# A change to a kernel

A Trainium2 kernel in raw Bass. Each change is traced through the code before it is run; then its result is given, and at the end why.

## The inputs

From the reference program:

~~~python
D_MODEL = 1024
BATCH = 1
SEQ = 512
DEPTH = 1
CTX_LEN = 256
GRID_W = 64
EPS = 1e-6
N_ATTN_HEADS = 8
ATTN_DH = 64
ATTN_DV = 2 * ATTN_DH
ATTN_QK_DIM = N_ATTN_HEADS * 2 * ATTN_DH
ATTN_V_DIM = N_ATTN_HEADS * ATTN_DV
ATTN_SCALE = ATTN_DH ** -0.5
ATTN_QBLOCK = 128
ROPE_THETA = 10000.0
ROPE_AXIS_DIM = ATTN_DH // 2
D_SSD = D_MODEL
SSD_HEADDIM = 64
SSD_HEADS = D_SSD // SSD_HEADDIM
SSD_GROUPS = 4
SSD_HPG = SSD_HEADS // SSD_GROUPS
SSD_STATE = 128
SSD_CONV_W = 3
SSD_CHUNK = 64
XBC_DIM = D_SSD + 2 * SSD_GROUPS * SSD_STATE
IN_SPLITS = (ATTN_QK_DIM, 2 * ATTN_QK_DIM, 2 * ATTN_QK_DIM + ATTN_V_DIM, 2 * ATTN_QK_DIM + ATTN_V_DIM + D_SSD, 2 * ATTN_QK_DIM + ATTN_V_DIM + D_SSD + XBC_DIM, 2 * ATTN_QK_DIM + ATTN_V_DIM + D_SSD + XBC_DIM + 2 * SSD_HEADS)
IN_COLS = IN_SPLITS[-1] + 2 * D_MODEL
N_EXPERTS = 64
EXPERT_FF = 256
SHARED_FF = 256
TOP_K = 8
N_EXPERT_GROUPS = 8
TOPK_GROUPS = 4
ROUTED_SCALE = 2.5
MOE_BLOCK = 128
DEPTH_2 = 2
N_MIXERS = 2
def setup_inputs(seed=0):
    out = dict(first_inputs(seed))
    for name, value in second_inputs(seed + 1).items():
        if name != "x":
            out[name + "_2"] = value
    return out
def setup_inputs(seed=0):
    import zlib
    import numpy as np
    out = dict(_drawn_inputs(seed))
    spreads = {}
    factors = {'lam_k2': 2.834,
     'd_skip': 2.707,
     'attn_norm_2': 2.748,
     'ffn_norm_2': 2.686,
     'a_q_norm_2': 8.0,
     'a_k_norm_2': 8.0,
     'b_gate_bias_f_2': 4.282,
     'b_gate_bias_b_2': 3.745,
     'b_out_norm_2': 6.084}
    for name, (base, spread) in spreads.items():
        noise = np.random.default_rng([zlib.crc32(name.encode()), seed]).standard_normal(out[name].shape)
        drawn = base * np.exp(spread * noise) if base else spread * noise
        out[name] = jnp.asarray(drawn.astype(out[name].dtype))
    for name, factor in factors.items():
        out[name] = (out[name] * factor).astype(out[name].dtype)
    return out
~~~

## The kernel

This version passes the check below. Parts that the changes do not touch are left out, as marked.

~~~python
from contextlib import ExitStack
import concourse.bass as bass
from concourse import mybir
from concourse.alu_op_type import AluOpType as ALU
ACT = mybir.ActivationFunctionType
AX = mybir.AxisListType
F32 = mybir.dt.float32
F32R = mybir.dt.float32r
BF16 = mybir.dt.bfloat16
I32 = mybir.dt.int32
U32 = mybir.dt.uint32
P = 128
D = 1024
KT = D // P
# ... lines 15 to 22 left out
E_N, E_F = 64, 256
MAXBLK = T * 8 // P + E_N
# ... lines 25 to 30 left out
ARENA = 40960
CHW = 2048
CH_ADA = 0
CH_QKV = CH_ADA + 2 * D // 256
CH_MOD = CH_QKV + 12
CH_XBC = CH_MOD + 4 * D // 256
CH_Z = CH_XBC + 8
CH_MERGE = CH_Z + 4
CH_OUT = CH_MERGE + 16
CH_SH = CH_OUT + 4
CH_DIL = CH_SH + 3
CH_DILO = CH_DIL + 36
CH_FF0 = CH_DILO + 4
CH_GLA = CH_FF0 + 33
CH_GLAR = CH_GLA + 8
# ... lines 46 to 52 stand in the diff
def _cols():
    at = 0
    for name, n in [("cc", 16), ("b_ada", 48), ("g_pre_mix", 8), ("g_post_mix", 8), ("g_pre_ffn", 8),
                    ("g_post_ffn", 8), ("g_subln", 1), ("conv_w", 48), ("conv_b", 16), ("d_skip", 8),
                    ("g_ssd", 8), ("attn_norm", 16), ("ffn_norm", 16), ("a_q_norm", 3), ("a_k_norm", 3),
                    ("b_out_norm", 8), ("lam", 256), ("dt_bias", 32), ("a_log", 32), ("router_bias", 64)]:
        VEC[name] = (at, n)
        at += n
    return at
NVEC = _cols()
CONSTS = ["ident", "ones", "rot", "pair", "triu", "tril", "triu_strict", "gtriu", "gtril"]
BLOCK1_SEMS = (
    "mod", "mod_turned", "ada_rows", "ada_turned", "ada_silu", "lam_exp", "lam_dots", "da_bias", "da_diff", "da_exp", "da_head", "da_ln", "da_max", "da_norm", "da_recip", "da_rstd",
    "da_scores", "da_sq", "da_ss", "da_turn", "da_turned", "da_values", "dt_abs", "dt_diff", "dt_ln",
    "dt_raw", "dt_sums", "dta", "qk_cos", "qk_out", "qk_raw", "qk_rot", "qk_sin", "ssd_btok", "ssd_bturn",
# ... lines 68 to 79 left out
def two_blocks(nc, wstream, x_t, ctx_t, vecs, consts, rope_t, gmask_t, dmask_t, iota_t, w_dt, w_router,
               we_gu, we_down, w_z, w_gate_fb, xs, ys, x_saved, out_t, dbg, stop):
    ctx = ExitStack()
    with ctx:
# ... lines 84 to 86 left out
        def sem(name):
            if name in BLOCK2_SEMS:
                name = BLOCK1_SEMS[BLOCK2_SEMS.index(name)]
            if name not in made:
                made[name] = ctx.enter_context(nc.semaphore(name))
            return made[name]
        ring_at = (nc.sbuf_base + 31) // 32 * 32
        ring = sb("ring", [P, NSLOT, CHW])
        ring_r = [nc.alloc_sbuf_tensor_at(f"ring_r{i}", [P, CHW], F32R, offset=ring_at + 4 * CHW * i)
                  for i in range(NSLOT)]
        arena_at = (nc.sbuf_base + 31) // 32 * 32
        arena = sb("arena", [P, ARENA])
        arena_r = [nc.alloc_sbuf_tensor_at(f"arena_r{i}", [P, CHW], F32R, offset=arena_at + 4 * CHW * i)
                   for i in range(ARENA // CHW)]
# ... lines 101 to 106 left out
        wrt = sb("wrt", [P, KT, E_N])
# ... lines 108 to 116 left out
        def view(at, *dims):
# ... lines 118 to 120 left out
            ap = arena[:, at:at + n]
# ... lines 122 to 125 left out
            return ap
        def rounded(at, n):
            assert at % CHW + n <= CHW
            return arena_r[at // CHW][:, at % CHW:at % CHW + n]
        def rounded_rows(at, rows):
            return [rounded(at + T * i, T) for i in range(rows)]
        def split(ap, *dims):
            if len(dims) == 2:
                return ap.rearrange("p (a b) -> p a b", b=dims[1])
            return ap.rearrange("p (a b c) -> p a b c", b=dims[1], c=dims[2])
        def v(name, a=0, n=None):
            at, m = VEC[name]
            return vec[:, at + a:at + a + (m if n is None else n)]
        C = {name: cst[:, i, :] for i, name in enumerate(CONSTS)}
        XT = view(0, KT, T)
# ... lines 141 to 147 stand in the diff
            def __init__(self, eng, name):
                self.eng, self.sem, self.n = eng, sem(name), 0
            def __call__(self, ins):
                ins.then_inc(self.sem, 1)
                self.n += 1
                self.eng.wait_ge(self.sem, self.n)
        def arrived(pe, c):
            pe.wait_ge(sem(f"slot{c % NSLOT}_full"), 16 * (c // NSLOT + 1))
        def wtile(c, k, j, n=P):
            return ring[:, c % NSLOT, k * 256 + j * P:k * 256 + j * P + n]
        def chunk_done(ins):
            ins.then_inc(sem("chunk_done"), 1)
        def load_exp_ln(act):
            act.preload_act_table_set("natural_log_exp_and_others")
        def run_of(c):
            return max(first for first in RUNS if first <= c)
        def whalf(c, part):
            first = run_of(c)
            if first in LO_APART:
                return rounded(WHL + (c - first) % 2 * 2 * CHW + part * CHW, CHW)
            return ring_r[c % NSLOT][:, :] if part else rounded(HI_AT[first][(c - first) % 2], CHW)
        def chunk_hi(act, c):
            arrived(act, c)
            if c - 2 >= run_of(c):
                act.wait_ge(sem("chunk_done"), c - 1)
            act.activation(whalf(c, 0), ring[:, c % NSLOT, :], ACT.Copy).then_inc(sem("chunk_hi"), 1)
        def chunk_lo(pool, c):
            pool.wait_ge(sem("chunk_hi"), SPLIT.index(c) + 1)
            pool.tensor_tensor(whalf(c, 1), ring[:, c % NSLOT, :], whalf(c, 0).bitcast(F32),
                               ALU.subtract).then_inc(sem("chunk_lo"), 1)
        def halves_ready(pe, c):
            pe.wait_ge(sem("chunk_lo"), SPLIT.index(c) + 1)
        def product(pe, out, c, at, rhs, start, stop, n=P):
            hi, lo = (whalf(c, part)[:, at:at + n] for part in range(2))
            pe.matmul(out, hi, rhs[0], start=start, stop=False)
            pe.matmul(out, hi, rhs[1], start=False, stop=False)
            return pe.matmul(out, lo, rhs[0], start=False, stop=stop)
        NLOAD = 9
        def ada_sync(sp):
            for dst, src in ((vec[:, :], vecs), (cst[:, :, :], consts), (XT, x_t), (view(R, KT, TC), ctx_t),
# ... lines 188 to 190 left out
                sp.dma_start(dst, src).then_inc(sem("loaded"), 16)
        def ada_scalar(act):
# ... lines 193 to 196 left out
            act.wait_ge(sem("chunk_done"), CH_ADA + 8)
            act.activation(ADA_OUT, ADA_ROWS, ACT.Copy).then_inc(sem("ada_rows"), 1)
        ADA_ROWS, ADA_OUT = pf[0:2, 0:2 * D], HT.rearrange("p a b -> p (a b)")[0:2, 0:2 * D]
        def ada_tensor(pe):
            pe.wait_ge(sem("ada_silu"), 1)
            for n in range(8):
                c = CH_ADA + n
                arrived(pe, c)
                for k in range(KT):
                    mm = pe.matmul(ADA_ROWS[:, n * 256:n * 256 + 256], cs[:, k, :], wtile(c, k, 0, 256),
                                   start=(k == 0), stop=(k == KT - 1))
                chunk_done(mm)
# ... lines 209 to 213 left out
        def ada_vector(dve):
# ... lines 215 to 222 left out
            link(dve.tensor_tensor(small[:, 4:5], small[:, 3:4], small[:, 2:3], ALU.subtract))
# ... lines 224 to 239 left out
        phases.append(dict(scalar=ada_scalar, tensor=ada_tensor, vector=ada_vector))
# ... lines 241 to 243 left out
        def norm(src, n, dst=None, scale=None, shift=None, residual=None, halves=None):
# ... lines 245 to 251 left out
            def scalar(act):
                load_exp_ln(act)
                for k in range(KT):
                    if k >= 2:
                        act.wait_ge(sem("norm_summed"), 8 * m + k - 1)
                    act.activation(sq[k % 2], src[:, k, :], ACT.Square).then_inc(sem("norm_sq"), 1)
# ... lines 258 to 261 left out
                if halves is not None:
                    for k in range(KT):
                        act.wait_ge(sem("norm_scaled"), 8 * m + k + 1)
                        act.activation(halves[0][k], tmp[k % 2], ACT.Copy).then_inc(sem("norm_out"), 1)
                elif dst is not None:
                    for k in range(KT):
                        act.wait_ge(sem("norm_scaled"), 8 * m + k + 1)
                        if shift is None:
                            act.activation(dst[:, k, :], tmp[k % 2], ACT.Copy).then_inc(sem("norm_out"), 1)
# ... lines 271 to 281 left out
            def vector(dve):
                def low(k):
                    dve.wait_ge(sem("norm_out"), 8 * m + k + 1)
                    dve.tensor_tensor(halves[1][k], tmp[k % 2], halves[0][k].bitcast(F32),
                                      ALU.subtract).then_inc(sem("norm_lo"), 1)
                dve.wait_ge(sem("norm_rstd"), m + 1)
                if halves is not None:
                    for k in range(KT):
# ... lines 290 to 292 left out
                        dve.scalar_tensor_tensor(tmp[k % 2], src[:, k, :], scale(k), rs, ALU.mult,
# ... lines 294 to 297 left out
                for k in range(KT):
                    if dst is not None:
                        if k >= 2:
                            dve.wait_ge(sem("norm_out"), 8 * m + k - 1)
                        if shift is None:
                            dve.scalar_tensor_tensor(tmp[k % 2], src[:, k, :], scale(k), rs, ALU.mult,
                                                     ALU.mult).then_inc(sem("norm_scaled"), 1)
                        else:
                            dve.tensor_tensor(tmp[k % 2], src[:, k, :], rs, ALU.mult).then_inc(sem("norm_scaled"), 1)
                    else:
                        dve.scalar_tensor_tensor(tmp[k % 2], src[:, k, :], scale(k), rs, ALU.mult,
# ... lines 309 to 311 left out
            phases.append(dict(scalar=scalar, tensor=tensor, vector=vector))
        HC = view(R, KT, TC)
        norm(XT, T, HT, lambda k: gain[:, A1 + k:A1 + k + 1], lambda k: mod[:, k, 0:1])
        norm(HC, TC, HC, lambda k: gain[:, A1 + 8 + k:A1 + 9 + k], lambda k: mod[:, k, 1:2])
        O1 = view(R + 2048, H1, T)
# ... lines 317 to 320 left out
        def acc(n):
            return pf[:, (n % 2) * 1536:(n % 2) * 1536 + 1536]
        def qkv_tensor(pe):
# ... lines 324 to 331 left out
            for ch in range(12):
                c = CH_QKV + ch
                a = acc(ch)
                arrived(pe, c)
                if ch >= 2:
                    pe.wait_ge(sem("qk_raw"), ch - 1)
                if ch < 8:
                    for j in range(2):
                        for k in range(KT):
                            mm = pe.matmul(a[:, j * 512:j * 512 + 512], wtile(c, k, j), HT[:, k, :],
                                           start=(k == 0), stop=(k == KT - 1))
                        if ch >= 4:
                            for k in range(KT):
                                mm = pe.matmul(a[:, 1024 + j * 256:1280 + j * 256], wtile(c, k, j), HC[:, k, :],
                                               start=(k == 0), stop=(k == KT - 1))
                else:
                    for t in range(AT):
                        for k in range(KT):
                            lhs = HC[:, k, t * P:t * P + P] if t < 2 else HT[:, k, (t - 2) * P:(t - 1) * P]
                            mm = pe.matmul(a[:, t * 256:t * 256 + 256], lhs, wtile(c, k, 0, 256),
                                           start=(k == 0), stop=(k == KT - 1))
                chunk_done(mm)
                if 1 <= ch < 9:
                    rotate(ch - 1)
        def qkv_scalar(act):
            for ch in range(12):
                a = acc(ch)
                act.wait_ge(sem("chunk_done"), CH_QKV + ch + 1)
                if ch < 8:
# ... lines 361 to 363 left out
                    if ch >= 4:
                        act.activation(K[:, 2 * (ch - 4):2 * (ch - 4) + 2, 0:TC], split(a[:, 1024:1536], 2, 256),
                                       ACT.Copy)
                    act.activation(view(W0 + (ch % 2) * 1024, 1024), a[:, 0:1024], ACT.Copy).then_inc(sem("qk_raw"), 1)
                else:
                    act.activation(V[:, :, (ch - 8) * 256:(ch - 7) * 256], split(a, AT, 256),
                                   ACT.Copy).then_inc(sem("qk_raw"), 1)
# ... lines 371 to 389 left out
        phases.append(dict(tensor=qkv_tensor, scalar=qkv_scalar, gpsimd=qkv_gpsimd, vector=qkv_vector))
# ... lines 391 to 398 left out
        def da_tensor(pe):
# ... lines 400 to 410 left out
            def turn(n):
# ... lines 412 to 415 left out
                if j == 0:
                    arrived(pe, c)
                for k in range(KT):
                    mm = pe.matmul(MOD_ROW, cs[:, k, :], wtile(c, k, j), start=(k == 0), stop=(k == KT - 1))
                if j == 1:
                    chunk_done(mm)
# ... lines 422 to 449 left out
        def da_vector(dve):
# ... lines 451 to 468 left out
            def head(h):
                dve.wait_ge(sem("da_rstd"), h + 1)
                dve.scalar_tensor_tensor(O1[:, h, :], bank(6), small[:, 6:7], view(SQ + 512, 512), ALU.mult,
# ... lines 472 to 481 left out
        def da_scalar(act):
            def turned(n):
# ... lines 484 to 487 left out
                act.activation(MOD_OUT, MOD_ROW, ACT.Copy)
                act.activation(wT(h)[:, :, qt * P:qt * P + P], split(bank(4, TA), AT, P),
                               ACT.Copy).then_inc(sem("da_turned"), 1)
# ... lines 491 to 518 left out
        NFILL = 8
        def fill(pool, buf, i):
            src = rope[:, :, :].rearrange("p a b -> p (a b)").unsqueeze(1).to_broadcast([P, NFILL, D])
            pool.dma_start(buf[i * NFILL * P:(i + 1) * NFILL * P, :].rearrange("(b p) d -> p b d", p=P),
                           src).then_inc(sem("filled"), 16)
        def fill_gpsimd(pool):
            for i in range(MAXBLK // NFILL):
                pool.wait_ge(sem("da_exp"), 4 * i + 1)
                fill(pool, xs, i)
        phases.append(dict(tensor=da_tensor, scalar=da_scalar, vector=da_vector, gpsimd=fill_gpsimd))
        XBC = view(R + 6144, 16, TA)
        Y = view(R + 18432, KT, T)
        SEGS = ((0, TC, 1024), (TC, T, 0))
        def xbc_tensor(pe):
            for t in range(AT):
                for k in range(KT):
                    lhs = HC[:, k, t * P:t * P + P] if t < 2 else HT[:, k, (t - 2) * P:(t - 1) * P]
                    mm = pe.matmul(bank(6, 32, t * 32), lhs, wdt[:, k, :], start=(k == 0), stop=(k == KT - 1))
            mm.then_inc(sem("dt_raw"), 1)
            for ch in range(8):
                c = CH_XBC + ch
                a = acc(ch)
                arrived(pe, c)
                if ch >= 2:
                    pe.wait_ge(sem("xbc_taps"), ch - 1)
                for j in range(2):
                    for k in range(KT):
                        pe.matmul(a[:, j * 512:j * 512 + 512], wtile(c, k, j), HT[:, k, :],
                                  start=(k == 0), stop=(k == KT - 1))
                    for k in range(KT):
                        mm = pe.matmul(a[:, 1024 + j * 256:1280 + j * 256], wtile(c, k, j), HC[:, k, :],
                                       start=(k == 0), stop=(k == KT - 1))
                chunk_done(mm)
        def part(a, j, base, n, lo, hi):
            at = base + j * n
            return a[:, at + lo:at + hi]
        def xbc_scalar(act):
# ... lines 556 to 559 left out
            for ch in range(8):
                act.wait_ge(sem("chunk_done"), CH_XBC + ch + 1)
                for j in range(2):
                    m = 2 * ch + j
                    for first, n, base in SEGS:
                        ins = act.activation(XBC[:, m, first:first + n], part(acc(ch), j, base, n, 0, n), ACT.Identity,
# ... lines 566 to 570 left out
        def xbc_vector(dve):
            link = Link(dve, "xbc_link")
            for ch in range(8):
                dve.wait_ge(sem("xbc_mid"), ch + 1)
                for lo, tap in ((0, 0), (1, 32)):
                    for j in range(2):
                        m = 2 * ch + j
                        for first, n, base in SEGS:
                            o = XBC[:, m, first + 1 - lo:first + n - lo]
                            ins = dve.scalar_tensor_tensor(o, part(acc(ch), j, base, n, lo, n - 1 + lo),
# ... lines 581 to 585 left out
        assert MAXBLK // NFILL == 2 * AT
# ... lines 587 to 594 left out
        def dt_vector(dve):
# ... lines 596 to 602 left out
            for d in range(2):
                ins = dve.scalar_tensor_tensor(DT[:, d], tmp[:, :, 16 * d:16 * d + 16], 0.0,
                                               view(S0 + 576, AT, 32)[:, :, 16 * d:16 * d + 16], ALU.max, ALU.add)
            link(ins)
            for d in range(2):
                ins = dve.scalar_tensor_tensor(
# ... lines 609 to 613 left out
            dve.tensor_tensor(flat(TOEND), bank(7, 192), flat(ACOL), ALU.subtract).then_inc(sem("dt_diff"), 1)
            dve.wait_ge(sem("xbc_silu"), 4)
            for j in range(KT):
                dve.tensor_scalar(Y[:, j, :], XBC[:, j, TC:TA], v("d_skip", j, 1), None, ALU.mult)
# ... lines 618 to 641 left out
        phases.append(dict(tensor=xbc_all_tensor, scalar=xbc_all_scalar, vector=xbc_all_vector))
# ... lines 643 to 698 left out
        def ssd_vector(dve):
# ... lines 700 to 705 left out
            for n, (d, t) in enumerate(STEPS):
                if n < NCTX:
                    xdt(n, d, t)
                if n >= NCTX:
# ... lines 710 to 714 left out
                    for q, hs in enumerate(halves):
                        dve.wait_ge(sem("ssd_rows"), 2 * m + q + 1)
                        dve.wait_ge(sem("ssd_erow"), 2 * m + q + 1)
                        dve.tensor_tensor(DM[:, hs, :], split(bank(4 + 2 * q, 1024), 8, P),
                                          ACOL[:, d, t, hs].unsqueeze(2).to_broadcast([P, 8, P]),
                                          ALU.subtract).then_inc(sem("ssd_sub"), 1)
# ... lines 721 to 731 left out
                    y = Y[:, :, (t - 2) * P:(t - 1) * P]
# ... lines 733 to 741 left out
        def ssd_scalar(act):
            for n, (d, t) in enumerate(STEPS):
# ... lines 744 to 746 left out
                act.activation(BTOK, bank(2), ACT.Copy).then_inc(sem("ssd_btok"), 1)
# ... lines 748 to 781 left out
        phases.append(dict(tensor=ssd_tensor, vector=ssd_vector, scalar=ssd_scalar, gpsimd=ssd_gpsimd))
# ... lines 783 to 785 left out
        def z_tensor(pe):
# ... lines 787 to 793 left out
            for g in range(4):
                c = CH_Z + g
                arrived(pe, c)
                if g >= 2:
                    pe.wait_ge(sem("z_silu"), g - 1)
                for j in range(2):
                    for k in range(KT):
                        mm = pe.matmul(acc(g)[:, j * 512:j * 512 + 512], wtile(c, k, j), HT[:, k, :],
                                       start=(k == 0), stop=(k == KT - 1))
                chunk_done(mm)
# ... lines 804 to 806 left out
        def z_scalar(act):
            def rstd(g):
                act.wait_ge(sem("z_gated"), g + 1)
                act.activation(ZQ[g % 2], Y[:, 2 * g:2 * g + 2, :], ACT.Square).then_inc(sem("z_sq"), 1)
# ... lines 811 to 817 left out
            for g in range(4):
                act.wait_ge(sem("chunk_done"), CH_Z + g + 1)
                if g >= 2:
                    act.wait_ge(sem("z_gated"), g - 1)
                act.activation(ZS[g % 2], split(acc(g)[:, 0:1024], 2, T), ACT.Silu).then_inc(sem("z_silu"), 1)
                if g:
                    rstd(g - 1)
            rstd(3)
        def z_vector(dve):
            for g in range(4):
                y = Y[:, 2 * g:2 * g + 2, :]
                dve.wait_ge(sem("z_silu"), g + 1)
                dve.tensor_tensor(y, y, ZS[g % 2], ALU.mult).then_inc(sem("z_gated"), 1)
                dve.wait_ge(sem("z_rstd"), g + 1)
                for j in range(2):
# ... lines 833 to 887 stand in the diff
                dve.tensor_tensor(dst, acc(1)[:, 0:1024], MG[q % 2], ALU.mult).then_inc(sem("merge_prod"), 1)
# ... lines 889 to 895 stand in the diff
        SHID = view(R + 4096, 2, T)
        WGU = [view(R + 5120 + 4096 * s, KT, 512) for s in range(2)]
        WD = [view(R + 13312 + 2048 * s, 2, D) for s in range(2)]
        XB = [view(R + 17408 + 1024 * s, D) for s in range(2)]
        XBT = [view(R + 19456 + 1024 * s, KT, P) for s in range(2)]
        YO = [view(R + 21504 + 1024 * s, D) for s in range(2)]
        HID = [view(R + 23552 + 256 * s, 256) for s in range(2)]
        HIDT = [view(R + 24064 + 256 * s, 2, P) for s in range(2)]
        SIL = [view(R + 24576 + 256 * s, 256) for s in range(2)]
        M0 = R + 25088
        SCO, SEL, MSK, REP, KEY = (view(M0 + 256 * i, TT, E_N) for i in range(5))
        WTS = view(M0 + 1280, TT, E_N)
        GS8 = view(M0 + 1536, TT, 8, 8)
        GSC = view(M0 + 1792, TT, 8)
        GMK = view(M0 + 1824, TT, 8)
        WSUM = view(M0 + 1856, TT)
        NB = view(M0 + 1860, E_N)
        INCL = view(M0 + 1924, E_N)
        START = view(M0 + 1988, E_N)
# ... lines 915 to 918 left out
        IOTA = view(M0 + 2212, MAXBLK)
        BEF = view(M0 + 2308, MAXBLK)
        BEI = view(M0 + 2404, MAXBLK).bitcast(I32)
        NPF = view(M0 + 2500, 1)
        NPI = view(M0 + 2501, 1).bitcast(I32)
        EVEN = view(M0 + 2502, MAXBLK // 2)
        CMP = view(R + 17408, MAXBLK, E_N)
        PICK = view(R + 17408, 32, E_N)
        CMPG = view(M0 + 2560, TT, 8, 8)
        CMPE = view(M0 + 2816, TT, 8, 8)
        def rt_sync_gpsimd(pool):
            pool.dma_start(view(M0 + 2148, 64 + MAXBLK), iota_t).then_inc(sem("iota_loaded"), 16)
            pool.wait_ge(sem("rt_dest"), 1)
            pool.wait_ge(sem("h2_tok"), 8)
            for t in range(TT):
                for k in range(8):
                    pool.indirect_dma_start(xs, bass.IndirectOffsetOnAxis(ap=DSTI[:, 8 * t + k:8 * t + k + 1], axis=0),
                                            H2TOK[:, t, :], None).then_inc(sem("scattered"), 16)
            pool.wait_ge(sem("scattered"), 16 * 32)
        def rt_tensor(pe):
            for t in range(TT):
                for k in range(KT):
                    mm = pe.matmul(bank(6, E_N, t * E_N), HT[:, k, t * P:t * P + P], wrt[:, k, :],
                                   start=(k == 0), stop=(k == KT - 1))
            mm.then_inc(sem("rt_logits"), 1)
            for c in range(2):
                arrived(pe, CH_SH + c)
                for j in range(2):
                    for k in range(KT):
                        mm = pe.matmul(acc(c)[:, j * 512:j * 512 + 512], wtile(CH_SH + c, k, j), HT[:, k, :],
                                       start=(k == 0), stop=(k == KT - 1))
                chunk_done(mm)
            for q in range(8):
                if q >= 2:
                    pe.wait_ge(sem("h2_tok"), q - 1)
                for i in range(4):
                    mm = pe.transpose(bank(2 + 3 * (q % 2), P, i * P), HT[:, 4 * (q % 2) + i, (q // 2) * P:(q // 2) * P + P],
# ... lines 956 to 958 left out
            for t in range(TT):
                for u in range(t + 1):
                    pe.matmul(bank(7, E_N, t * E_N), C["triu_strict"] if u == t else C["ones"], MSK[:, u, :],
                              start=(u == 0), stop=(u == t))
            for u in range(TT):
                mm = pe.matmul(bank(6, E_N, 256), C["ones"], MSK[:, u, :], start=(u == 0), stop=(u == TT - 1))
            mm.then_inc(sem("rt_pos"), 1)
        def rt_scalar(act):
            act.wait_ge(sem("rt_logits"), 1)
            act.activation(SCO.rearrange("p a b -> p (a b)"), bank(6, 256), ACT.Sigmoid).then_inc(sem("rt_scores"), 1)
            act.wait_ge(sem("chunk_done"), CH_SH + 1)
            act.activation(SHID, split(acc(0)[:, 0:1024], 2, T), ACT.Silu).then_inc(sem("sh_silu"), 1)
            for q in range(8):
                act.wait_ge(sem("h2_turn"), q + 1)
                act.activation(H2TOK[:, q // 2, 512 * (q % 2):512 * (q % 2) + 512], bank(2 + 3 * (q % 2)),
                               ACT.Copy).then_inc(sem("h2_tok"), 1)
        def rt_vector(dve):
# ... lines 976 to 981 left out
            link(dve.tensor_tensor(SEL, SCO, v("router_bias").unsqueeze(1).to_broadcast([P, TT, E_N]), ALU.add))
# ... lines 983 to 1013 left out
            link(dve.tensor_tensor(WTS, WTS, WSUM.unsqueeze(2).to_broadcast([P, TT, E_N]), ALU.mult))
            dve.wait_ge(sem("rt_pos"), 1)
            cnt = bank(6, E_N, 256)
# ... lines 1017 to 1019 left out
            link(dve.tensor_tensor_scan(INCL, C["ones"][:, 0:E_N], NB, 0.0, ALU.mult, ALU.add))
            link(dve.tensor_tensor(START, INCL, NB, ALU.subtract))
            link(dve.tensor_scalar(START, START, 128.0, 1.0, ALU.mult, ALU.add))
            link(dve.tensor_tensor(KEY, split(bank(7, 256), TT, E_N), START.unsqueeze(1).to_broadcast([P, TT, E_N]),
# ... lines 1024 to 1030 left out
            cmp_in = INCL[0:1, :].unsqueeze(1).to_broadcast([1, MAXBLK, E_N])
            link(dve.tensor_tensor(CMP[0:1], cmp_in, IOTA[0:1, :].unsqueeze(2).to_broadcast([1, MAXBLK, E_N]), ALU.is_le))
            link(dve.tensor_reduce(BEF[0:1, :], CMP[0:1], AX.X, ALU.add))
            dve.tensor_scalar(BEI[0:1, :], BEF[0:1, :], float(E_N - 1), None, ALU.min).then_inc(sem("rt_blocks"), 1)
            link(dve.tensor_scalar(EVEN[0:1, :], IOTA[0:1, 0:MAXBLK:2], INCL[0:1, E_N - 1:E_N], None, ALU.is_lt))
            link(dve.tensor_reduce(NPF[0:1, :], EVEN[0:1, :], AX.X, ALU.add))
            dve.tensor_copy(NPI[0:1, :], NPF[0:1, :]).then_inc(sem("rt_blocks"), 1)
            for t in range(TT):
                for k in range(8):
                    dve.scalar_tensor_tensor(PICK[:, 8 * t + k, :], KEY[:, t, :], DST8[:, t, k:k + 1], WTS[:, t, :],
                                             ALU.is_equal, ALU.mult, accum_out=W8[:, t, k:k + 1])
            dve.wait_ge(sem("sh_silu"), 1)
            dve.wait_ge(sem("chunk_done"), CH_SH + 2)
            dve.tensor_tensor(SHID, SHID, split(acc(1)[:, 0:1024], 2, T), ALU.mult)
        phases.append(dict(tensor=rt_tensor, scalar=rt_scalar, vector=rt_vector, gpsimd=rt_sync_gpsimd))
        MOE_STAGE = len(phases)
        def pairs(eng):
            return eng.value_load(NPI[0:1, 0:1], min_val=T * 8 // P // 2, max_val=MAXBLK // 2)
        def moe_sync(sp):
            sp.wait_ge(sem("rt_blocks"), 2)
            sp.wait_ge(sem("stage_ended"), 4 * MOE_STAGE)
# ... lines 1052 to 1063 stand in the diff
            def store(i):
                for s in range(2):
                    sp.wait_ge(sem(f"moe_y{s}"), i + 2)
                    sp.dma_start(ys[bass.ds(i * 256 + s * P, P), :], YO[s]).then_inc(sem(f"moe_out{s}"), 16)
            load(0)
            with sp.Fori(1, n) as i:
                load(i)
                store(i - 1)
            store(n - 1)
            for s in range(2):
                sp.wait_ge(sem(f"moe_out{s}"), n * 16 + 16)
                sp.dma_start(BEF[0:1, s:s + 1], IOTA[0:1, s:s + 1]).then_inc(sem("moe_rows_out"), 16)
        def moe_tensor(pe):
            for name in ("moe_x_used", "moe_gu_used", "moe_d_used"):
                pe.sem_inc(sem(name), 2)
# ... lines 1079 to 1104 left out
        def moe_scalar(act):
            act.sem_inc(sem("moe_y0"), 1)
            act.sem_inc(sem("moe_out0"), 16)
            with act.Fori(0, pairs(act)) as i:
                act.wait_ge(sem("moe_x_used"), i * 2 + 3)
                act.activation(XBT[0].rearrange("p a b -> p (a b)"), pf[:, 0:1024], ACT.Copy).then_inc(sem("moe_xt0"), 1)
# ... lines 1111 to 1114 left out
                act.activation(HIDT[0].rearrange("p a b -> p (a b)"), bank(6, 256), ACT.Copy).then_inc(sem("moe_hidt0"), 1)
                act.wait_ge(sem("moe_d_used"), i * 2 + 3)
                act.wait_ge(sem("moe_out0"), i * 16 + 16)
                act.activation(YO[0], pf[:, 0:1024], ACT.Copy).then_inc(sem("moe_y0"), 1)
# ... lines 1119 to 1134 left out
        phases.append(dict(tensor=moe_tensor, scalar=moe_scalar, vector=moe_vector, gpsimd=moe_gpsimd))
        GB = [view(R + 5120 + 1024 * i, D) for i in range(8)]
        F = view(R + 13312, KT, T)
        def gather_gpsimd(pool):
            for n in range(32):
                if n >= 8:
                    pool.wait_ge(sem("g_used"), n - 7)
                pool.indirect_dma_start(GB[n % 8], None, ys, bass.IndirectOffsetOnAxis(ap=DSTI[:, n:n + 1], axis=0)
# ... lines 1143 to 1153 left out
        def gather_tensor(pe):
            c = CH_SH + 2
            arrived(pe, c)
# ... lines 1157 to 1161 left out
            for j in range(KT):
# ... lines 1163 to 1165 left out
                if j == KT - 1:
                    chunk_done(mm)
        def gather_scalar(act):
            act.wait_ge(sem("chunk_done"), CH_SH + 3)
            for j in range(KT):
                act.activation(F[:, j, :], bank(j), ACT.Copy)
        phases.append(dict(tensor=gather_tensor, scalar=gather_scalar, vector=gather_vector, gpsimd=gather_gpsimd))
        norm(F, T, None, lambda k: gain[:, G2 + k:G2 + k + 1], residual=XT)
        BLOCK1_STAGES = len(phases)
# ... lines 1175 to 1181 left out
        DH = (rounded_rows(R + 22528, KT), rounded_rows(4096, KT))
# ... lines 1183 to 1193 left out
        phases[-1]["gpsimd"] = dil_load_gpsimd
# ... lines 1195 to 1213 left out
        def dil_tensor(pe):
            def project(h, aside=None):
                hq, g, s, j = dil_half(h)
                c = CH_DIL + h // 2
# ... lines 1218 to 1225 left out
                if j == 0:
                    halves_ready(pe, c)
# ... lines 1228 to 1230 left out
                if s < 2:
                    for k in range(KT):
                        between(k)
                        mm = product(pe, out, c, k * 256 + j * P, (DH[0][k], DH[1][k]), k == 0, k == KT - 1)
                else:
                    for x in range(2 * KT):
# ... lines 1237 to 1240 left out
                        hi, lo = (half[k][:, tokens] for half in DH)
                        whi, wlo = (whalf(c, part)[:, k * 256:k * 256 + 256] for part in range(2))
                        o = out[:, (t % 2) * 256:(t % 2) * 256 + 256]
                        pe.matmul(o, hi, whi, start=(k == 0), stop=False)
                        pe.matmul(o, hi, wlo, start=False, stop=False)
# ... lines 1246 to 1248 left out
                else:
                    chunk_done(mm)
# ... lines 1251 to 1307 left out
        def dil_scalar(act):
            def evacuate(h):
# ... lines 1310 to 1315 left out
                else:
                    act.wait_ge(sem("chunk_done"), CH_DIL + h // 2 + 1)
                    if h // 2 + 2 < 36:
                        chunk_hi(act, CH_DIL + h // 2 + 2)
                if n is None:
                    act.activation(dv(hq, g)[:, 2 * j:2 * j + 2, :].rearrange("p a b -> p (a b)"), bank(5 + h % 2),
                                   ACT.Copy).then_inc(sem("dil_evac"), 1)
                else:
# ... lines 1324 to 1326 left out
                    act.activation(DRAW, bank(5 + h % 2), ACT.Copy)
# ... lines 1328 to 1335 left out
            def turned(u):
# ... lines 1337 to 1339 left out
                act.activation(DPT[score_pair(u)].rearrange("p a b -> p (a b)"), bank(2, TA),
                               ACT.Copy).then_inc(sem("dil_turned"), 1)
# ... lines 1342 to 1348 left out
            chunk_hi(act, CH_DIL)
            chunk_hi(act, CH_DIL + 1)
# ... lines 1351 to 1364 left out
        def dil_gpsimd(pool):
            chunk_lo(pool, CH_DIL)
            chunk_lo(pool, CH_DIL + 1)
            for h in range(4 * NH):
# ... lines 1369 to 1374 left out
                if h % 2 == 1 and h // 2 + 2 < 36:
                    chunk_lo(pool, CH_DIL + h // 2 + 2)
            pool.wait_ge(sem("chunk_done"), CH_DIL + 36)
# ... lines 1378 to 1430 left out
        phases.append(dict(tensor=dil_tensor, scalar=dil_scalar, vector=dil_vector, gpsimd=dil_gpsimd))
        def project_out(name, base, src):
            def tensor(pe):
                for n in range(4):
                    arrived(pe, base + n)
                    if n >= 2:
                        pe.wait_ge(sem(name), n - 1)
                    for j in range(2):
                        for k in range(KT):
                            mm = pe.matmul(acc(n)[:, j * 512:j * 512 + 512], wtile(base + n, k, j), src[:, k, :],
                                           start=(k == 0), stop=(k == KT - 1))
                    chunk_done(mm)
            def vector(dve):
                for n in range(4):
                    x = XT[:, 2 * n:2 * n + 2, :]
                    dve.wait_ge(sem("chunk_done"), base + n + 1)
                    dve.tensor_tensor(x, x, split(acc(n)[:, 0:1024], 2, T), ALU.add).then_inc(sem(name), 1)
            phases.append(dict(tensor=tensor, vector=vector))
        project_out("dil_proj", CH_DILO, OD)
        HHL = (rounded_rows(R + 20480, KT), rounded_rows(R + 24576, KT))
        FHL = (rounded_rows(R + 8192, FF_PARTS[0]), rounded_rows(R + 8192 + FF_PARTS[0] * T, FF_PARTS[0]))
        FS = [view(R + 28672 + 512 * i, T) for i in range(2)]
        FV = [view(R + 29696 + 512 * i, T) for i in range(2)]
        def swiglu(f, base):
# ... lines 1455 to 1459 left out
            def tensor(pe):
                for part, (first, tiles, t0) in enumerate(parts):
                    for n in range(tiles):
                        c = first + n
                        halves_ready(pe, c)
# ... lines 1465 to 1468 left out
                        for j in range(2):
                            for k in range(KT):
                                mm = product(pe, acc(n)[:, j * 512:j * 512 + 512], c, k * 256 + j * P,
                                             (HHL[0][k], HHL[1][k]), k == 0, k == KT - 1)
                        chunk_done(mm)
                    for b in range(tiles * KT):
                        o, k = divmod(b, tiles)
                        c = first + tiles + b // 16
                        if b % 16 == 0:
                            halves_ready(pe, c)
# ... lines 1479 to 1482 left out
                        mm = product(pe, down(o), c, (b % 16) * P, (FHL[0][k], FHL[1][k]),
                                     k == 0, k == tiles - 1)
                        if b % 16 == 15:
                            chunk_done(mm)
            def scalar(act):
                chunk_hi(act, base)
                chunk_hi(act, base + 1)
                for first, tiles, t0 in parts:
                    for n in range(tiles):
                        c = first + n
                        act.wait_ge(sem("chunk_done"), c + 1)
                        if t0 + n >= 2:
                            act.wait_ge(S("value"), t0 + n - 1)
                        act.activation(FS[n % 2], acc(n)[:, 0:512], ACT.Silu).then_inc(S("silu"), 1)
                        chunk_hi(act, c + 2)
                        act.wait_ge(S("value"), t0 + n + 1)
                        act.activation(FHL[0][n], FV[n % 2], ACT.Copy).then_inc(S("hid_hi"), 1)
                    for c in range(first + tiles, first + tiles * 3 // 2):
                        if c + 2 < base + 33:
                            chunk_hi(act, c + 2)
            def gpsimd(pool):
                for c in range(base, base + 33):
                    chunk_lo(pool, c)
            def vector(dve):
                for part, (first, tiles, t0) in enumerate(parts):
                    def low(n):
                        dve.wait_ge(S("hid_hi"), t0 + n + 1)
                        dve.tensor_tensor(FHL[1][n], FV[n % 2], FHL[0][n].bitcast(F32),
                                          ALU.subtract).then_inc(S("hid_lo"), 1)
                    for n in range(tiles):
# ... lines 1513 to 1515 left out
                        dve.tensor_tensor(FV[n % 2], acc(n)[:, 512:1024], FS[n % 2], ALU.mult).then_inc(S("value"), 1)
# ... lines 1517 to 1519 left out
                    for o in range(KT):
                        dve.wait_ge(sem("chunk_done"), first + tiles + (tiles * o + tiles - 1) // 16 + 1)
# ... lines 1522 to 1524 left out
            phases.append(dict(tensor=tensor, scalar=scalar, vector=vector, gpsimd=gpsimd))
        norm(XT, T, None, lambda k: v("ffn_norm", k, 1), halves=HHL)
        swiglu(0, CH_FF0)
        norm(XT, T, HT, lambda k: v("attn_norm", 8 + k, 1))
# ... lines 1529 to 1541 left out
        phases[-1]["gpsimd"] = lin_load_gpsimd
        def lin_tensor(pe):
            for d in range(2):
                for k in range(KT):
                    mm = pe.matmul(pf[32 * d:32 * d + 16, 3072:3584], wdt[:, k, 16 * d:16 * d + 16], HT[:, k, :],
# ... lines 1547 to 1555 left out
            for n in range(8):
                c = CH_GLA + n
                arrived(pe, c)
                if n >= 2:
                    pe.wait_ge(sem("lin_evac"), n - 1)
                if n < 4:
                    for j in range(2):
                        for k in range(KT):
                            mm = pe.matmul(acc2(n)[:, j * 512:j * 512 + 512], wtile(c, k, j), HT[:, k, :],
                                           start=(k == 0), stop=(k == KT - 1))
                else:
                    for t in range(TT):
                        for k in range(KT):
                            mm = pe.matmul(acc2(n)[:, t * 256:t * 256 + 256], HT[:, k, t * P:t * P + P],
                                           wtile(c, k, 0, 256), start=(k == 0), stop=(k == KT - 1))
                chunk_done(mm)
        def lin_scalar(act):
            act.wait_ge(sem("lin_z"), 1)
            for d in range(2):
                ins = act.activation(ZT[32 * d:32 * d + 16, :], pf[32 * d:32 * d + 16, 3072:3584], ACT.Copy)
            ins.then_inc(sem("lin_zt"), 1)
            for i in range(8):
                act.wait_ge(sem("lin_gate"), i + 1)
                act.activation(LA[:, i // TT, i % TT, :], bank(6 + i % 2), ACT.Copy).then_inc(sem("lin_raw"), 1)
# ... lines 1580 to 1583 left out
            for n in range(8):
                act.wait_ge(sem("chunk_done"), CH_GLA + n + 1)
                if n < 4:
                    dst = (LQ, LK)[n // 2][:, 2 * (n % 2):2 * (n % 2) + 2, :]
                    act.activation(dst, split(acc2(n), 2, T), ACT.Copy).then_inc(sem("lin_evac"), 1)
                else:
                    act.activation(LV[:, :, (n - 4) * 256:(n - 3) * 256], split(acc2(n), TT, 256),
                                   ACT.Copy).then_inc(sem("lin_evac"), 1)
        def lin_vector(dve):
# ... lines 1593 to 1596 left out
            dve.scalar_tensor_tensor(la, la, 0.0, LTMP, ALU.min, ALU.subtract)
        phases.append(dict(tensor=lin_tensor, scalar=lin_scalar, vector=lin_vector))
# ... lines 1599 to 1610 left out
        def gla_tensor(pe):
            for h in range(GH):
# ... lines 1613 to 1643 left out
                for e in range(2):
                    for c in range(NC):
# ... lines 1646 to 1648 left out
                        for d in range(2):
                            steps.append((LV[rows, c // 2, h * 256 + e * P:h * 256 + e * P + P], AM[d][rows, c // 2, :]))
# ... lines 1651 to 1655 left out
        def gla_vector(dve):
# ... lines 1657 to 1661 left out
            for h in range(GH):
                for d in range(2):
# ... lines 1664 to 1670 left out
                    dve.tensor_tensor(split(KEL[d], NC, GC), BLS[:, d, :].unsqueeze(2).to_broadcast([P, NC, GC]),
                                      split(bank(d), NC, GC), ALU.subtract).then_inc(sem("gla_diff"), 1)
# ... lines 1673 to 1689 left out
        def gla_scalar(act):
            for h in range(GH):
# ... lines 1692 to 1700 left out
                for d in range(2):
                    i = 2 * h + d
                    act.wait_ge(sem("gla_kturn"), i + 1)
                    act.activation(KET[d].rearrange("p a b -> p (a b)"), bank(4 + d), ACT.Copy).then_inc(sem("gla_kturned"), 1)
                act.wait_ge(sem("gla_omm"), h + 1)
                for odd in range(2):
                    dst = OG[:, 2 * h:2 * h + 2, :].rearrange("p a (c o t) -> p a c o t", o=2, t=GC)[:, :, :, odd, :]
                    src = split(pf[:, 1024 * odd:1024 * odd + 1024], 2, 512)[:, :, 0:T // 2]
# ... lines 1709 to 1718 left out
        phases.append(dict(tensor=gla_tensor, scalar=gla_scalar, vector=gla_vector, gpsimd=gla_gpsimd))
# ... lines 1720 to 1739 left out
        def lgate_scalar(act):
            for g in range(GH):
# ... lines 1742 to 1745 left out
                act.wait_ge(sem("chunk_done"), CH_GLAR + g + 1)
                act.activation(LS[g % 2], split(acc(g)[:, 0:1024], 2, T), ACT.Silu).then_inc(sem("lg_silu"), 1)
# ... lines 1748 to 1752 left out
        def lgate_vector(dve):
            link = Link(dve, "lg_link")
            for g in range(GH):
                y = OG[:, 2 * g:2 * g + 2, :]
                dve.wait_ge(sem("lg_rstd"), g + 1)
                for j in range(2):
                    ins = dve.scalar_tensor_tensor(y[:, j, :], y[:, j, :], v("b_out_norm", 2 * g + j, 1), LR[g % 2],
# ... lines 1760 to 1763 left out
        phases.append(dict(tensor=lgate_tensor, scalar=lgate_scalar, vector=lgate_vector))
# ... lines 1765 to 1783 left out
        def _(sp):
            ada_sync(sp)
            for c in range(CH_END if stop is None else LIMIT):
# ... lines 1787 to 1789 left out
                if last in SPLIT and run_of(last) in LO_APART:
                    sp.wait_ge(sem("chunk_lo"), SPLIT.index(last) + 1)
                elif last >= 0:
                    sp.wait_ge(sem("chunk_done"), last + 1)
                sp.dma_start(ring[:, c % NSLOT, :], wstream[c]).then_inc(sem(f"slot{c % NSLOT}_full"), 16)
            if stop is None:
                sp.wait_ge(sem("stage_ended"), 4 * len(phases))
                sp.dma_start(out_t, XT).then_inc(sem("out"), 16)
                sp.wait_ge(sem("out"), 16)
            else:
                sp.wait_ge(sem("stage_ended"), 4 * len(phases[:stop]))
                sp.dma_start(dbg, arena[:, :]).then_inc(sem("out"), 16)
                sp.dma_start(out_t, arena[:, 0:4096].rearrange("p (k t) -> p k t", t=T)).then_inc(sem("out"), 16)
                sp.wait_ge(sem("out"), 32)
# ... lines 1804 to 1925 left out
~~~

## The check

Each version is built for the chip and then run in the instruction-level simulator with its race detector on. The run must end, and the outputs must be finite and agree with the reference within bounds. A version can fail by a data race, a semaphore race, a deadlock, NaN or inf, wrong values, a read of memory that it has not written, or a refusal by the build. The simulator fills memory that was never written with NaN and refuses most reads of bytes that still belong to an earlier tile.

## Change 1, to the kernel above

~~~diff
--- before.py
+++ after.py
@@ -46,7 +46,7 @@
 CH_GLAO = CH_GLAR + 4
 CH_FF1 = CH_GLAO + 4
 CH_END = CH_FF1 + 33
-RUNS = {CH_DIL: 36, CH_FF0: 33, CH_FF1: 33}
+RUNS = {CH_MERGE: 20, CH_DIL: 36, CH_FF0: 33, CH_FF1: 33}
 SPLIT = [c for first, n in RUNS.items() for c in range(first, first + n)]
 LO_APART = (CH_FF0, CH_FF1)
 VEC = {}
@@ -141,7 +141,7 @@
         HT = view(4096, KT, T)
         R = 8192
         WHL = R
-        HI_AT = {CH_DIL: (0, CHW)}
+        HI_AT = {CH_MERGE: (R, R + 30720), CH_DIL: (0, CHW)}
         A1, A2, G1, G2 = 0, 16, 24, 32
         phases = []
         class Link:
@@ -833,55 +833,82 @@
                     ins = dve.scalar_tensor_tensor(y[:, j, :], y[:, j, :], v("g_ssd", 2 * g + j, 1), ZR[g % 2],
                                                    ALU.mult, ALU.mult)
                 ins.then_inc(sem("z_out"), 1)
-        def fill_end_gpsimd(pool):
-            pool.wait_ge(sem("filled"), 16 * 2 * (MAXBLK // NFILL))
         phases.append(dict(tensor=z_tensor, scalar=z_scalar, vector=z_vector))
         MERGED = view(R + 6144, KT, T)
         MG = [view(R + 10240 + 1024 * i, 1024) for i in range(2)]
         MT = view(R + 12288, 1024)
         MIX = view(R + 13312, KT, T)
+        SOURCES = (HT, O1, Y, MERGED)
+        HALVES = [(rounded_rows(hi, KT), rounded_rows(at, KT)) for hi, at in
+                  ((R + 22528, 4096), (R + 26624, R + 2048), (R + 13312, R + 18432), (R + 22528, R + 6144))]
+        def source_hi(act, x, k):
+            act.activation(HALVES[x][0][k], SOURCES[x][:, k, :], ACT.Copy).then_inc(sem("source_hi"), 1)
+        def source_lo(dve, x, k):
+            dve.wait_ge(sem("source_hi"), 8 * x + k + 1)
+            dve.tensor_tensor(HALVES[x][1][k], SOURCES[x][:, k, :], HALVES[x][0][k].bitcast(F32),
+                              ALU.subtract).then_inc(sem("source_lo"), 1)
         def merge_tensor(pe):
+            def products(n, x, fresh):
+                c = CH_MERGE + n
+                halves_ready(pe, c)
+                for j in range(2):
+                    for k in range(KT):
+                        if fresh and j == 0:
+                            pe.wait_ge(sem("source_lo"), 8 * x + k + 1)
+                        mm = product(pe, acc(n)[:, j * 512:j * 512 + 512], c, k * 256 + j * P,
+                                     (HALVES[x][0][k], HALVES[x][1][k]), k == 0, k == KT - 1)
+                chunk_done(mm)
             for n in range(16):
-                c = CH_MERGE + n
-                src = (HT, O1, HT, Y)[n % 4]
-                arrived(pe, c)
                 if n >= 2 and n % 2 == 0:
                     pe.wait_ge(sem("merge_gate"), n // 2)
                 if n >= 2 and n % 2 == 1:
                     pe.wait_ge(sem("merge_prod"), n // 2)
-                for j in range(2):
-                    for k in range(KT):
-                        mm = pe.matmul(acc(n)[:, j * 512:j * 512 + 512], wtile(c, k, j), src[:, k, :],
-                                       start=(k == 0), stop=(k == KT - 1))
-                chunk_done(mm)
+                products(n, (0, 1, 0, 2)[n % 4], n in (0, 1, 3))
             for n in range(4):
-                c = CH_OUT + n
-                arrived(pe, c)
-                if n == 0:
-                    pe.wait_ge(sem("merge_sum"), 4)
                 if n < 2:
                     pe.wait_ge(sem("merge_gate"), 8)
                     pe.wait_ge(sem("merge_prod"), 8)
                 else:
                     pe.wait_ge(sem("mix_out"), n - 1)
-                for j in range(2):
-                    for k in range(KT):
-                        mm = pe.matmul(acc(n)[:, j * 512:j * 512 + 512], wtile(c, k, j), MERGED[:, k, :],
-                                       start=(k == 0), stop=(k == KT - 1))
-                chunk_done(mm)
+                products(16 + n, 3, n == 0)
         def merge_scalar(act):
+            chunk_hi(act, CH_MERGE)
+            for k in range(KT):
+                source_hi(act, 0, k)
+            chunk_hi(act, CH_MERGE + 1)
+            for x in (1, 2):
+                for k in range(KT):
+                    source_hi(act, x, k)
             for q in range(8):
-                act.wait_ge(sem("chunk_done"), CH_MERGE + 2 * q + 1)
+                c = CH_MERGE + 2 * q
+                act.wait_ge(sem("chunk_done"), c + 1)
                 if q >= 2:
                     act.wait_ge(sem("merge_prod"), q - 1)
                 act.activation(MG[q % 2], acc(0)[:, 0:1024], ACT.Sigmoid).then_inc(sem("merge_gate"), 1)
+                chunk_hi(act, c + 2)
+                if q == 7:
+                    act.wait_ge(sem("merge_sum"), 3)
+                    for k in range(6):
+                        source_hi(act, 3, k)
+                chunk_hi(act, c + 3)
+            act.wait_ge(sem("merge_sum"), 4)
+            for k in (6, 7):
+                source_hi(act, 3, k)
             for n in range(4):
                 act.wait_ge(sem("chunk_done"), CH_OUT + n + 1)
+                if n < 2:
+                    chunk_hi(act, CH_OUT + n + 2)
                 act.activation(MIX[:, 2 * n:2 * n + 2, :], split(acc(n)[:, 0:1024], 2, T),
                                ACT.Copy).then_inc(sem("mix_out"), 1)
         def merge_vector(dve):
+            for x in range(3):
+                for k in range(KT):
+                    source_lo(dve, x, k)
             for q in range(8):
                 m = MERGED[:, 2 * (q // 2):2 * (q // 2) + 2, :].rearrange("p a b -> p (a b)")
+                if q == 7:
+                    for k in range(6):
+                        source_lo(dve, 3, k)
                 dve.wait_ge(sem("chunk_done"), CH_MERGE + 2 * q + 2)
                 dve.wait_ge(sem("merge_gate"), q + 1)
                 dst = m if q % 2 == 0 else MT
@@ -889,7 +916,13 @@
                 if q % 2 == 1:
                     dve.wait_ge(sem("merge_prod"), q + 1)
                     dve.tensor_tensor(m, m, MT, ALU.add).then_inc(sem("merge_sum"), 1)
-        phases.append(dict(tensor=merge_tensor, scalar=merge_scalar, vector=merge_vector, gpsimd=fill_end_gpsimd))
+            for k in (6, 7):
+                source_lo(dve, 3, k)
+        def merge_gpsimd(pool):
+            for c in range(CH_MERGE, CH_MERGE + 20):
+                chunk_lo(pool, c)
+            pool.wait_ge(sem("filled"), 16 * 2 * (MAXBLK // NFILL))
+        phases.append(dict(tensor=merge_tensor, scalar=merge_scalar, vector=merge_vector, gpsimd=merge_gpsimd))
         norm(MIX, T, None, lambda k: gain[:, G1 + k:G1 + k + 1], residual=XT)
         norm(XT, T, HT, lambda k: gain[:, A2 + k:A2 + k + 1], lambda k: mod[:, 24 + k, 0:1])
         H2TOK = view(R, TT, D)
@@ -1052,12 +1085,15 @@
             n = pairs(sp)
             def load(i):
                 for s in range(2):
-                    e = sp.value_load(BEI[0:1, bass.ds(i * 2 + s, 1)], min_val=0, max_val=E_N - 1)
                     sp.wait_ge(sem("moe_x_used"), i * 2 + (s + 1))
                     sp.dma_start(XB[s], xs[bass.ds(i * 256 + s * P, P), :]).then_inc(sem(f"moe_x{s}"), 16)
+                for s in range(2):
+                    e = sp.value_load(BEI[0:1, bass.ds(i * 2 + s, 1)], min_val=0, max_val=E_N - 1)
                     sp.wait_ge(sem("moe_gu_used"), i * 2 + (s + 1))
                     sp.dma_start(WGU[s].rearrange("p a b -> p (a b)"),
                                  we_gu[bass.ds(e, 1)].rearrange("o p n -> (o p) n")).then_inc(sem(f"moe_wgu{s}"), 16)
+                for s in range(2):
+                    e = sp.value_load(BEI[0:1, bass.ds(i * 2 + s, 1)], min_val=0, max_val=E_N - 1)
                     sp.wait_ge(sem("moe_d_used"), i * 2 + (s + 1))
                     sp.dma_start(WD[s].rearrange("p a b -> p (a b)"),
                                  we_down[bass.ds(e, 1)].rearrange("o p n -> (o p) n")).then_inc(sem(f"moe_wd{s}"), 16)
~~~

### Trace

1. Hunks in order.
 - `RUNS` gains `CH_MERGE: 20`, so `SPLIT` starts with 20 new entries and later indices move by 20.
 - `HI_AT` gains columns R and R+30720 (R = 8192) for the high halves of weight chunks.
 - `fill_end_gpsimd` goes; its `filled` wait moves to the end of `merge_gpsimd`.
 - `SOURCES`, `HALVES`, `source_hi`, `source_lo` are new, with semaphores `source_hi` and `source_lo`.
 - The merge tensor, scalar and vector bodies go over to three-term products, and a Pool body makes the low halves of weights.
 - `moe_sync.load` is split into three loops over s: x, gate/up, down.

2. Chunk numbers. `CH_OUT = CH_MERGE + 16` and `CH_SH = CH_OUT + 4`, so 20 chunks are exactly merge and out. The run is first in the dict, so `SPLIT.index` gives 0..19 there and 20 onward for `CH_DIL`. Does `run_of` now catch a plain chunk such as CH_SH? The sync loop tests `last in SPLIT and run_of(last) in LO_APART`, so the membership test closes it; merge chunks fall to the `chunk_done` wait. That is the right wait, because `whalf(c, 1)` is the ring slot and PE reads it until `chunk_done`.

3. Does `chunk_hi` run in SPLIT order, as `SPLIT.index(c) + 1` requires? ACT issues 0, 1 first; q = 0 gives 2, 3; q = 3 gives 8, 9; q = 7 gives 16, 17; the out loop at n = 0, 1 gives 18, 19. That is 20 in order. Pool's `range(CH_MERGE, CH_MERGE + 20)` matches. Block 2 then continues at index 20 on both engines.

4. Addresses. HC is R..R+2048, O1 R+2048..R+6144, MERGED R+6144..R+10240, MG to R+12288, MT to R+13312, MIX to R+17408, Y R+18432..R+22528. New: HT high R+22528..R+26624, O1 high to R+30720, chunk high R+30720..R+32768, which ends at 40960 = `ARENA`. Y high lies on MIX; MERGED high lies on HT high; chunk high 0 lies on HC. The assert in `rounded`: 38912 is 19·2048, the last of 20 views; rows from 21504 start at remainder 1024 and step by 512, so none crosses. All legal.

5. Are the old contents dead? HC's last printed reader is `xbc_tensor`, and XBC's are in the SSD stages, earlier phases. `stage_ended` is counted at four per phase; the body that enforces it is left out, and the existing aliasing of MERGED over XBC needs the same separation. What the z phase keeps above R+22528 is not printed, but no printed merge line reads anything from there apart from the new halves.

6. In-place low halves. `source_lo` waits for `8 * x + k + 1`, reads the source row, subtracts the high half and overwrites that source row. ACT's read of the row precedes the wait. HT, O1 and Y have no other reader in the merge: every matmul now uses `HALVES`. HT is rewritten by the following norm. No stale full-precision read remains.

7. Weight halves, c = CH_MERGE+2. ACT waits for arrival and `chunk_done >= c - 1`, meaning chunk 0 is finished; high buffer 0 is free, both of PE and of Pool, since PE waited for `chunk_lo` of chunk 0. Pool waits for `chunk_hi` 3, then overwrites the slot in place after ACT read it. PE drops `arrived`, but `halves_ready` follows Pool, which follows ACT, which did `arrived`. The Pool cross-core hazard that the GPSIMD page describes is one core reading partitions that another wrote in the preceding Pool instruction; this is elementwise between ACT-made and DMA-made data.

8. Can the merge loop deadlock? q = 0: ACT waits for chunk 0, gates, makes high 2, then for high 3 waits for `chunk_done` of chunk 1. PE n = 1 needs `source_lo` 16 and low half 1, both issued earlier. DVE runs its 24 low halves before any product; ACT has issued all 24 high halves before q = 0.
 Middle, q = 3: high 9 waits for n = 7, which waits for `merge_prod` 3, the q = 2 product; that needs `merge_gate` 3, already given. No cycle.

9. q = 7. ACT waits for n = 14, the last use of HT high, so MERGED high may overwrite it. `merge_sum` 3 covers q = 1, 3, 5, rows 0..5. DVE's q = 6 writes rows 6, 7, disjoint. DVE stops at `source_lo(3, 0..5)` before the q = 7 product: does PE n = 15 need that product? It waits for `merge_prod` 7, which q = 6 supplied. ACT's chunk 16 needs n = 14; chunk 17 needs n = 15; both come. Then the last sum, `source_hi` for rows 6, 7 and their low halves follow.

10. Out loop. PE n = 0 waits for `merge_gate` 8, `merge_prod` 8, then `source_lo` 25..32, exactly 32 in total. The removed `merge_sum` 4 wait is implied by `source_lo` 32. n = 1 uses chunk 17. ACT at n = 0 waits for chunk 16 and makes high 18 in buffer 0, then writes MIX over Y high; n = 15 precedes chunk 16 on PE, whose matmuls complete in program order, as the Trainium skill's TensorE page states. n = 2 waits for `mix_out` 1 and low 18. Complete.

11. DVE read-after-write on itself: the sum into MERGED increments `merge_sum`, ACT waits for it, ACT raises `source_hi`, and DVE waits for that. This meets the warning that the drain does not order a same-engine read.

12. PSUM and accuracy. acc(0) starts at bank 0 and acc(1) at bank 3, gated as before. Each group starts at k = 0 with `start=True` only on high·high and stops on the last low·high. The dropped term is low·low, so the sum stays close to fp32; near-tied router choices downstream are the only sensitivity.

13. MoE loads. With the counters seeded at 2, `load(0)` needs at most 2. `load(1)` needs 3, then 4 on each of three counters; all are reached by finishing pair 0, whose data all came from `load(0)` and whose output buffers are seeded. The old order also ended on `moe_d_used` 4 before `store(0)`. The tensor body is left out. Each e is loaded again from an unchanged BEI before its use.

14. Names. `source_hi` and `source_lo` are new semaphores; 256 exist per core according to the Trainium skill's architecture page, and the total cannot be formed. `chunk_hi` and `chunk_lo` now run in block 1 too; whether `BLOCK2_SEMS` lists them is in lines left out.

15. Weighing: no printed line leads to a failure. The riskiest new access is MERGED high over HT high, closed by `act.wait_ge(sem("chunk_done"), c + 1)` at q = 7. What stays open is the unseen semaphore list and the z-phase layout. The forecast is a pass.

Verdict before the run: it passes the check (chance of passing: 82 in 100).

### Result

The version passed the check.

## Why change 1 passed

A near version failed with a data race:

~~~text
RaceCondition: Single-core race (core 0)
READ(arena) without proper synchronization with prior op WRITE(arena) which is DVE instruction #532, but this READ is only synchronized with DVE instructions through #531.
Prior Instruction I-16654 : DVE TensorTensor wait:S[merge_prod]>=6 out=[dt.float32@arena_set+16384:[[40960, 128], [1, 1024]]] in=[dt.float32@arena_set+16384:[[40960, 128], [1, 1024]], dt.float32@arena_set+20480:[[40960, 128], [1, 1024]]] op=AluOpType.add  update:S[merge_sum]++1
[cut]
~~~

From that version to this one:

~~~diff
--- before.py
+++ after.py
@@ -888,4 +888,5 @@
                 chunk_hi(act, c + 2)
                 if q == 7:
+                    act.wait_ge(sem("merge_sum"), 3)
                     for k in range(6):
                         source_hi(act, 3, k)
~~~

The place that could most easily break is q = 7 in `merge_scalar`. ACT reads MERGED rows 0 to 5 there, ahead of the final `act.wait_ge(sem("merge_sum"), 4)`. The line `act.wait_ge(sem("merge_sum"), 3)` keeps this right: the third increment comes from the add at q = 5, which writes rows 4 and 5.

The near version lacks only that line. Its message names the DVE add waiting on `merge_prod` >= 6, with output at 16384. MERGED starts at R+6144 = 14336, and row 4 is 4·512 = 2048 further, so this is the q = 5 add. The reader is cut from the message; likely it is `source_hi(act, 3, 4)` on ACT.

At q = 7, ahead of these reads, ACT's other waits on compute engines are `merge_prod` 6 and `chunk_done` for n = 14. Both reach DVE only as far as the q = 5 product, which matches "only synchronized with DVE instructions through #531"; the add, #532, comes next.

The rule comes from the message and the code: a semaphore raised by one instruction does not cover the next instruction on that engine. Rows 6 and 7 wait for `merge_sum` 4.

On a chip. No chip run of this version is shown, and a pass in the simulator leaves that open.

The trace in hindsight. The forecast was right. Step 9 decided it: "`merge_sum` 3 covers q = 1, 3, 5, rows 0..5", which is the very ordering the near version lost. Step 15 names the write of MERGED high over HT high as the riskiest access; the near run shows the read of MERGED, settled in step 9, was the fragile one. Steps 5, 13 and 14 rested partly on left-out lines: the z-phase layout, the MoE tensor body and the semaphore list. The pass settles those doubts for the simulator.

To carry over. When a change makes another engine read a buffer part-way through its accumulation, check that the reader waits on the increment of the last instruction that writes those rows, or of a later compute instruction on that engine, not on one raised by the instruction before it.
